# A change to a kernel

A Trainium2 kernel in raw Bass. Each change is traced through the code before it is run; then its result is given, and at the end why.

## The inputs

From the reference program:

~~~python
D_MODEL = 1024
BATCH = 1
SEQ = 512
DEPTH = 1
CHUNK = 64
EPS = 1e-6
ROPE_THETA = 10000.0
N_BRANCH = 3
D_BRANCH = 1024
MLSTM_HEADS = 4
MLSTM_HD = 256
D_MLSTM = MLSTM_HEADS * MLSTM_HD
CONV_W = 4
MLSTM_F_BIAS = 3.0
DSA_HEADS = 8
DSA_HD = 128
D_DSA = DSA_HEADS * DSA_HD
IDX_HEADS = 8
IDX_HD = 64
DSA_TOPK = 256
Q_BLOCK = 128
N_MEM = 256
MEM_HEADS = 4
MEM_HD = 256
D_MEM = MEM_HEADS * MEM_HD
SPLITS = (2 * D_MLSTM, D_MLSTM, 2 * MLSTM_HEADS, D_MLSTM, D_MLSTM,
          D_DSA, D_DSA, D_DSA, D_DSA, IDX_HEADS * IDX_HD, IDX_HD, IDX_HEADS,
          D_MEM, D_MEM, N_BRANCH * D_MODEL)
D_IN = (2 * D_MLSTM + D_MLSTM + 2 * MLSTM_HEADS + D_MLSTM + D_MLSTM
        + 4 * D_DSA + IDX_HEADS * IDX_HD + IDX_HD + IDX_HEADS
        + 2 * D_MEM + N_BRANCH * D_MODEL)
kernel_name = 'hybrid_mlstm_dsa_memxattn_block'
_drawn_inputs = setup_inputs
def setup_inputs(seed: int = 0) -> dict:
    key = jax.random.key(seed)
    ks = jax.random.split(key, 18)
    f32 = jnp.float32
    nrm = lambda k, shape, scale: jax.random.normal(k, shape, f32) * scale
    gain = lambda k, shape: 1.0 + 0.02 * jax.random.normal(k, shape, f32)
    x = jax.random.normal(ks[0], (BATCH, SEQ, D_MODEL), f32)
    mem = jax.random.normal(ks[1], (BATCH, N_MEM, D_MODEL), f32)
    offsets = jax.random.randint(ks[2], (BATCH, 1), 0, 1024, dtype=jnp.int32)
    positions = offsets + jnp.arange(SEQ, dtype=jnp.int32)[None, :]
    gate_off = jnp.array([0.0, MLSTM_F_BIAS], f32)[None, :, None]
    return {
        'x': x,
        'mem': mem,
        'positions': positions,
        'norm_g': gain(ks[3], (DEPTH, D_MODEL)),
        'mem_norm_g': gain(ks[4], (DEPTH, D_MODEL)),
        'w_in': nrm(ks[5], (DEPTH, D_MODEL, D_IN), D_MODEL ** -0.5),
        'conv_w': nrm(ks[6], (DEPTH, CONV_W, 2 * D_MLSTM), CONV_W ** -0.5),
        'conv_b': nrm(ks[7], (DEPTH, 2 * D_MLSTM), 0.01),
        'mlstm_gate_b': gate_off + nrm(ks[8], (DEPTH, 2, MLSTM_HEADS), 0.1),
        'mlstm_norm_g': gain(ks[9], (DEPTH, MLSTM_HEADS, MLSTM_HD)),
        'dsa_q_norm_g': gain(ks[10], (DEPTH, DSA_HD)),
        'dsa_k_norm_g': gain(ks[11], (DEPTH, DSA_HD)),
        'mem_q_norm_g': gain(ks[12], (DEPTH, MEM_HD)),
        'mem_k_norm_g': gain(ks[13], (DEPTH, MEM_HD)),
        'w_mem_kv': nrm(ks[14], (DEPTH, D_MODEL, 2 * D_MEM), D_MODEL ** -0.5),
        'w_branch': nrm(ks[15], (DEPTH, N_BRANCH, D_BRANCH, D_MODEL), D_BRANCH ** -0.5),
        'w_out': nrm(ks[16], (DEPTH, D_MODEL, D_MODEL), D_MODEL ** -0.5),
    }
def setup_inputs(seed=0):
    import zlib
    import numpy as np
    out = dict(_drawn_inputs(seed))
    spreads = {}
    factors = {'norm_g': 6.448,
     'mem_norm_g': 8.0,
     'conv_b': 8.0,
     'mlstm_norm_g': 8.0,
     'dsa_q_norm_g': 8.0,
     'dsa_k_norm_g': 8.0,
     'mem_q_norm_g': 8.0,
     'mem_k_norm_g': 8.0}
    for name, (base, spread) in spreads.items():
        noise = np.random.default_rng([zlib.crc32(name.encode()), seed]).standard_normal(out[name].shape)
        drawn = base * np.exp(spread * noise) if base else spread * noise
        out[name] = __import__('jax').numpy.asarray(drawn.astype(out[name].dtype))
    for name, factor in factors.items():
        out[name] = (out[name] * factor).astype(out[name].dtype)
    return out
~~~

## The kernel

This version passes the check below. Parts that the changes do not touch are left out, as marked.

~~~python
from contextlib import ExitStack
import numpy as np
import concourse.bass as bass
from concourse import mybir
F32 = mybir.dt.float32
F32R = mybir.dt.float32r
I32 = mybir.dt.int32
ALU = mybir.AluOpType
ACT = mybir.ActivationFunctionType
AX = mybir.AxisListType.X
P = 128
S = 512
D = 1024
TT = S // P
KT = D // P
KH = KT // 2
MEM = 256
MT = MEM // P
CONV = 4
X_TILES = (1, 2, 3, 0)
# ... lines 21 to 27 stand in the diff
M_HEADS, M_HD = 4, 256
TOPK = 128
EPS = 1e-6
ARENA = 9472
P_BLOCKS = 13
# ... lines 33 to 44 left out
I_COLS = I_HD + I_HEADS + 2 * A_HEADS
# ... lines 46 to 71 left out
KV_PANEL, IDX_PANEL = (0, 1, 2, 4), 3
# ... lines 73 to 82 left out
class Steps:
    def __init__(self, eng, sem):
        self.eng, self.sem, self.n, self.turn, self.base, self.per = eng, sem, 0, None, 0, 0
# ... lines 86 to 94 left out
        self.turn, self.per, self.base, self.entered = turn, per, self.n - first * per, self.n
# ... lines 96 to 99 left out
        self.turn = None
def hybrid_block(nc, x, mem, positions, norm_g, mem_norm_g, w_in, conv_w, conv_b, mlstm_gate_b,
# ... lines 102 to 104 left out
    with ctx:
        def sb(name, shape, dt=F32):
            return ctx.enter_context(nc.sbuf_tensor(name, shape, dt))
        def sem(name):
            return ctx.enter_context(nc.semaphore(name))
# ... lines 110 to 112 left out
        w_hi = sb("w_hi", [P, 2, KH, S], F32R)
        w_lo = sb("w_lo", [P, 2, KH, S], F32R)
        y_hi = sb("y_hi", [P, KT, S], F32R)
        y_lo = sb("y_lo", [P, KT, S], F32R)
        yF = sb("yF", [P, KT * S])
# ... lines 118 to 123 left out
        cols = sb("cols", [P, 92])
        gqk = sb("gqk", [P, 2])
# ... lines 126 to 136 left out
        def rounded(name, at, n):
            return nc.alloc_sbuf_tensor_at(name, [P, n], F32R, offset=at)
        x_in = yF[:, :].rearrange("p (t n) -> p t n", t=TT)
        mem_in = merged[:, 0:MT * D].rearrange("p (t n) -> p t n", t=MT)
        g_row = arena[:, 0:D]
        memg_rows = arena[0:KT, D:D + P]
        memg_col = cols[:, 0:KT]
        x_sc = arena[:, 2 * D:4 * D].rearrange("p (b n) -> p b n", b=2)
        junk = arena[:, 4 * D:5 * D]
        idx2_raw = arena[:, 8 * D - KT * I_COLS:8 * D].rearrange("p (k n) -> p k n", k=KT)
        vec_rows = arena[0:92, 5 * D:5 * D + P]
        gain_rows = arena[:, 7 * D + P:7 * D + 3 * P]
        y_flat = [y[:, :, :].rearrange("p k n -> p (k n)") for y in (y_hi, y_lo)]
# ... lines 150 to 156 stand in the diff
        ang = arena[:, 6 * D:6 * D + 256]
        turns = arena[:, 6 * D + 256:6 * D + 512]
        cosd = arena[:, 6 * D + 512:6 * D + 768].rearrange("p (t n) -> p t n", t=TT)
        sind = arena[:, 6 * D + 768:7 * D].rearrange("p (t n) -> p t n", t=TT)
        invf = arena[:, 7 * D:7 * D + 64]
        pos_i = small[:, 0:4].bitcast(I32)
# ... lines 163 to 222 left out
        scratch = small2[0:1, 48:52]
        banks = [ctx.enter_context(nc.psum_tensor(f"proj{b}", [P, S], F32)) for b in range(4)]
        att = [ctx.enter_context(nc.psum_tensor(f"att{b}", [P, S], F32)) for b in range(4)]
        x_landed = [sem(f"x_landed{t}") for t in range(TT)]
        mem_landed = [sem(f"mem_landed{n}") for n in range(2 * MT)]
        g_landed, memg_landed, memg_turned = sem("g_landed"), sem("memg_landed"), sem("memg_turned")
        memg_copied, mem_hi = sem("memg_copied"), sem("mem_hi")
        half_turned, half_hi, half_lo = sem("half_turned"), sem("half_hi"), sem("half_lo")
        piece_landed = [None if j in LAST_PIECES else sem(f"piece_landed{j}") for j in range(len(PIECES))]
        ident_set = sem("ident_set")
        small_landed, vec_landed, ang_landed = sem("small_landed"), sem("vec_landed"), sem("ang_landed")
        w_landed, idx2_landed = [sem("w_landed0"), sem("w_landed1")], sem("idx2_landed")
        w_hi_done, w_lo_done, w_used = sem("w_hi_done"), sem("w_lo_done"), sem("w_used")
        w_first_hi, w_first_lo = sem("w_first_hi"), sem("w_first_lo")
        idx2_hi_done, idx2_lo_done = sem("idx2_hi_done"), sem("idx2_lo_done")
        proj_done = [sem(f"proj_done{b}") for b in range(4)]
# ... lines 239 to 242 left out
        x_turned, xT_hi, xT_lo = sem("x_turned"), sem("xT_hi"), sem("xT_lo")
        vec_turned, vec_copied = sem("vec_turned"), sem("vec_copied")
        ang_ready, sincos, tabs32, tabs_ready = sem("ang_ready"), sem("sincos"), sem("tabs32"), sem("tabs_ready")
# ... lines 246 to 252 left out
        logits, relued, summed = sem("logits"), sem("relued"), sem("summed")
# ... lines 254 to 275 left out
        a_scale, a_hnd, a_turned, a_y, a_ozd = (sem("a_scale"), sem("a_hnd"), sem("a_turned"), sem("a_y"),
                                                sem("a_ozd"))
        g_merged, ones_set = sem("g_merged"), sem("ones_set")
        ys_hi, ys_lo = sem("ys_hi"), sem("ys_lo")
        x_again, out_sent = sem("x_again"), sem("out_sent")
# ... lines 281 to 286 stand in the diff
            return w[k0 * P:(k0 + KH) * P, bass.ds(c0, n)].rearrange("(k p) n -> p k n", p=P)
        wi, wkv, wo = w_in[0], w_mem_kv[0], w_out[0]
        wb = [w_branch[0, j] for j in range(3)]
        def turns_of(eng, steps, n, per, body):
            body(0, True, False)
# ... lines 292 to 299 left out
        def _(sp):
            def load(p, parts):
                for kh in range(2):
                    sp.wait_ge(w_lo_done, p * 2 + (kh - 1))
                    at = 0
                    for w, c0, n in parts:
                        sp.dma_start(w_raw[:, kh, :, at:at + n], w_cols(w, kh * KH, c0, n)).then_inc(w_landed[kh], 16)
                        at += n
            def load_half(p, w, c0, kh):
                sp.wait_ge(w_lo_done, p * 2 + kh - 1)
                sp.dma_start(w_raw[:, kh], w_cols(w, kh * KH, c0, 512)).then_inc(w_landed[kh], 16)
            def load_x(tiles):
                for t in tiles:
                    sp.dma_start(x_in[:, t], x[0, t * P:(t + 1) * P, :]).then_inc(x_landed[t], 16)
            def load_mem(n):
                m, half = half_tile(n)
                at = slice(half * 512, (half + 1) * 512)
                sp.dma_start(mem_in[:, m, at], mem[0, m * P:(m + 1) * P, at]).then_inc(mem_landed[n], 16)
            def load_piece(j, c0):
                kh, k0, k1 = PIECES[j]
                sp.dma_start(w_raw[:, kh, k0:k1, :], wkv[(kh * KH + k0) * P:(kh * KH + k1) * P, c0:c0 + 512]
                             .rearrange("(k p) n -> p k n", p=P))\
# ... lines 322 to 344 stand in the diff
                sp.dma_start(vec_rows[80:88, :], mlstm_norm_g[0].rearrange("h (b n) -> (h b) n", n=P)).then_inc(vec_landed, 16)
                sp.dma_start(vec_rows[88:90, :], mem_q_norm_g[0].rearrange("(b n) -> b n", n=P)).then_inc(vec_landed, 16)
                sp.dma_start(vec_rows[90:92, :], mem_k_norm_g[0].rearrange("(b n) -> b n", n=P)).then_inc(vec_landed, 16)
                sp.dma_start(gain_rows[:, 0:P], dsa_q_norm_g.partition_broadcast(P)).then_inc(small_landed, 16)
                sp.dma_start(gain_rows[:, P:2 * P], dsa_k_norm_g.partition_broadcast(P)).then_inc(small_landed, 16)
                sp.dma_start(gate_b, mlstm_gate_b[0].rearrange("k h -> h k")).then_inc(small_landed, 16)
            load(IDX_PANEL, [(wi, C_QI, 512)])
            load(KV_PANEL[3], [(wkv, 3 * 512, 512)])
            with sp.Fori(0, M_HEADS) as h:
                load(h + MS[0], [(wi, h * M_HD + C_QM, M_HD), (wi, h * M_HD + C_ZM, M_HD)])
            with sp.Fori(0, B_HEADS) as h:
                load(h * 2 + BS[0], [(wi, h * P + (C_QB + c * D), P) for c in range(3)])
                load(h * 2 + (BS[0] + 1), [(wi, h * P + C_ZB, P), (wi, h * P + (C_GATE + 2 * D), P), (wb[2], h * P, P)])
            with sp.Fori(0, A_HEADS) as h:
# ... lines 359 to 365 left out
            sp.wait_ge(ys_lo, 3 * KT)
            for t in range(TT):
                sp.dma_start(x_in[:, t], x[0, t * P:(t + 1) * P, :]).then_inc(x_again, 16)
            with sp.Fori(0, 2) as c:
                load(c + OUT[0], [(wo, c * 512, 512)])
            for c in range(2):
                for t in range(TT):
                    sp.wait_ge(bank_empty[t], OUT[2][t] + c + 1)
                    sp.dma_start(out[0, t * P:(t + 1) * P, c * 512:(c + 1) * 512],
                                 x_in[:, t, c * 512:(c + 1) * 512]).then_inc(out_sent, 16)
            sp.wait_ge(out_sent, 16 * 2 * TT)
        @block.tensor
        def _(pe):
            mm, turn = nc.tensor.matmul, nc.tensor.transpose
# ... lines 380 to 391 left out
            def panel(p, blocks, hooks=None):
                hooks = hooks or {}
                slot = 0
                for kh in range(2):
                    pe.wait_ge(w_lo_done, p * 2 + (kh + 1))
                    for n, (b, used, lhs, rhs, width, before) in enumerate(blocks):
# ... lines 398 to 406 left out
                        if kh == 1:
                            ins.then_inc(proj_done[b], 1)
                        elif n == len(blocks) - 1:
                            ins.then_inc(w_used, 1)
            def w_as_lhs(c0):
                return lambda kh: [lambda k, k0, w=w: w[:, kh, k, c0:c0 + P] for w in (w_hi, w_lo)]
            def w_as_rhs(n):
                return lambda kh: [lambda k, k0, w=w: w[:, kh, k, 0:n] for w in (w_hi, w_lo)]
            def tokens(pair, t):
                return lambda kh: [lambda k, k0, w=w: w[:, k0 + k, t * P:(t + 1) * P] for w in pair]
            def all_tokens(pair):
                return lambda kh: [lambda k, k0, w=w: w[:, k0 + k, :] for w in pair]
            hT, yT = (hT_hi, hT_lo), (y_hi, y_lo)
            def y_split(times):
                return [(ys_lo, (times - 1) * KT + (kh + 1) * KH) for kh in range(2)]
            def turn_tile(n):
                tile, half = half_tile(n)
                if n < 2 * MT:
                    pe.wait_ge(mem_landed[n], 16)
                else:
                    pe.wait_ge(x_scaled, tile - MT + 1)
                if n in (2, 3):
                    pe.wait_ge(xT_lo, n - 1)
# ... lines 430 to 440 stand in the diff
            def vector_transposes():
                pe.wait_ge(vec_landed, 16 * 5)
                pe.wait_ge(xT_lo, 9)
                turn(att[2][:, 0:92], vec_rows, ident[0:92, 0:92]).then_inc(vec_turned, 1)
            def ki_transposes():
                pe.wait_ge(bank_empty[NARROW_BANK], 2)
                pe.wait_ge(xT_lo, 10)
                for t in range(TT):
                    ins = turn(att[3][:, t * I_COLS:(t + 1) * I_COLS], kiF[:, t * P:(t + 1) * P],
                               ident[0:I_COLS, 0:I_COLS])
                ins.then_inc(ki_turned, 1)
            def gates_to_rows():
                pe.wait_ge(gates_copied, 1)
                pe.wait_ge(xT_lo, 12)
# ... lines 455 to 459 left out
            def k_transposes():
                pe.wait_ge(k_low, 1)
                pe.wait_ge(gates_read, 1)
                pe.wait_ge(vec_copied, 1)
# ... lines 464 to 479 left out
            def logit(u):
# ... lines 481 to 489 left out
                mm(att[u % 3][:, 0:n], q, idxT[6][:, 0:n], start=True, stop=False)
                mm(att[u % 3][:, 0:n], q, idxT[7][:, 0:n], start=False, stop=True).then_inc(logits, 1)
            def some(call, lo, hi):
                return [lambda u=u: call(u) for u in range(lo, hi)]
            memT = (memT_hi, memT_lo)
            def kv_panel(i, hooks, by_piece=(None, None)):
                p = KV_PANEL[i]
                for kh in range(2):
                    if by_piece[kh] is None:
                        pe.wait_ge(w_lo_done, 2 * p + kh + 1)
                    for m in range(MT):
                        slot = 2 * kh + m
                        for hook in hooks.get(slot, ()):
                            hook()
# ... lines 504 to 513 stand in the diff
                            ins.then_inc(proj_done[b], 1)
                        elif m == MT - 1:
                            ins.then_inc(w_used, 1)
            def warm(n):
                for _ in range(n):
                    turn(att[3][:, 0:P], ident[:, :], ident[:, :])
            pe.wait_ge(ident_set, 1)
            warm(WARM_TURNS[0])
            pe.wait_ge(memg_landed, 16)
# ... lines 523 to 531 stand in the diff
            vector_transposes()
            pe.wait_ge(idx2_lo_done, 1)
            pe.wait_ge(bank_empty[NARROW_BANK], 1)
            for kh in range(2):
                pe.wait_ge(xT_lo, 11 + kh)
                ins = products(banks[NARROW_BANK][0:I_COLS, :],
                               [lambda k, k0, w=w: w[:, k0 + k, :] for w in (idx2_hi, idx2_lo)],
                               all_tokens(hT)(kh), kh * KH, kh == 0, kh == 1)
            ins.then_inc(proj_done[NARROW_BANK], 1)
            idx_mid = {(1, 0): [ki_transposes], (1, 1): [gates_to_rows],
                       (3, 1): some(logit, 2, 4) + some(q_transposes, 2, 3)}
            idx_before = {(2, 1): [k_transposes], (3, 0): some(q_transposes, 0, 2), (3, 1): some(logit, 0, 2)}
            for t in range(1, TT):
                b = IDX_BANKS[t]
                for kh in range(2):
                    pe.wait_ge(w_lo_done, 2 * IDX_PANEL + kh + 1)
# ... lines 548 to 553 left out
                    if kh == 1:
                        ins.then_inc(proj_done[b], 1)
                    elif t == TT - 1:
                        ins.then_inc(w_used, 1)
# ... lines 558 to 676 left out
            def a_spread_max(h):
# ... lines 678 to 681 left out
                mm(att[0][:, :], pick[:, 0, :], maxrow, start=True, stop=True).then_inc(a_spread, 1)
# ... lines 683 to 745 left out
        def _(act):
            A_ = nc.scalar.activation
            steps = Steps(act, act_step)
            def split_hi(p, kh, loads, n, before=None):
                act.wait_ge(w_landed[kh], loads * 16)
                if kh == 1 and before is not None:
                    act.wait_ge(proj_done[before[0]], before[1])
                elif kh == 0 and not (isinstance(p, int) and p == 0):
                    act.wait_ge(w_used, p)
                A_(w_hi[:, kh, :, 0:n], w_raw[:, kh, :, 0:n], ACT.Copy).then_inc(w_hi_done, 1)
            def split_y(src, tiles=range(KT)):
                for k in tiles:
                    A_(y_hi[:, k, :], src[:, k * S:(k + 1) * S], ACT.Copy).then_inc(ys_hi, 1)
            def square(i):
                if i < MT:
                    act.wait_ge(mem_landed[i], 16)
                    act.wait_ge(mem_landed[MT + i], 16)
                else:
                    act.wait_ge(x_landed[X_TILES[i - MT]], 16)
                if i:
                    act.wait_ge(x_ssq, i)
                src = mem_in[:, i] if i < MT else x_in[:, X_TILES[i - MT]]
                A_(junk, src, ACT.Square, accum_out=xss[:, i:i + 1]).then_inc(x_ssq, 1)
            def mem_high(n):
# ... lines 770 to 786 stand in the diff
                act.wait_ge(x_turned, n + 1)
                i, half = half_tile(n)
                c = X_TILES[i - MT]
                A_(hT_hi[:, half * 4:half * 4 + 4, c * P:(c + 1) * P],
                   att[TURN_BANK[n]][:, :].rearrange("p (k n) -> p k n", k=4), ACT.Copy).then_inc(xT_hi, 1)
            def piece_high(j):
                kh, k0, k1 = PIECES[j]
                if j in LAST_PIECES:
                    act.wait_ge(w_landed[kh], LAST_PIECES[j])
                else:
                    act.wait_ge(piece_landed[j], 16)
                if j == 6:
                    act.wait_ge(w_used, 1)
                A_(w_hi[:, kh, k0:k1, :], w_raw[:, kh, k0:k1, :], ACT.Copy)\
                    .then_inc(w_hi_done if j in LAST_PIECES else w_first_hi, 1)
# ... lines 802 to 808 left out
            def kv_evac(i, m):
                b = 2 * (i % 2) + m
                act.wait_ge(proj_done[b], KV_BANK_USES[i] + 1)
                if i == 0:
                    act.wait_ge(x_rstd, m + 1)
                if i < 2:
                    A_(km_raw[:, m * D + i * 512:m * D + (i + 1) * 512], banks[b][:, :], ACT.Copy, scale=xrs[:, m:m + 1])\
                        .then_inc(bank_empty[b], 1)
                else:
                    if i == 2 and m == 0:
                        act.wait_ge(x_turned, 12)
# ... lines 820 to 843 stand in the diff
            square(1)
            split_hi(1, 1, 2, 512, (1, 1))
            kv_evac(0, 0)
# ... lines 847 to 852 stand in the diff
            square(3)
# ... lines 854 to 862 stand in the diff
            A_(idx2_hi, idx2_raw, ACT.Copy).then_inc(idx2_hi_done, 1)
            high(10)
# ... lines 865 to 879 stand in the diff
                    .then_inc(q_high, 1)
            def idx_copy(f):
                n = (2, 3, 4, 5, 6, 7, 0, 1)[f]
                act.wait_ge(idx_turned, n + 1)
                A_(idxT[f], att[(3, 0, 3, 3, 3, 3, 1, 2)[f]][:, :], ACT.Copy).then_inc(idx_copied, 1)
            def gate_copies():
                act.wait_ge(ki_turned, 1)
                k4 = att[3][:, 0:TT * I_COLS].rearrange("p (t n) -> p t n", t=TT)
                A_(wi8, k4[:, :, I_HD:I_HD + I_HEADS], ACT.Copy, scale=float(np.float32(I_HEADS ** -0.5)))
                A_(ifr, k4[:, :, I_HD + I_HEADS:I_COLS], ACT.Copy).then_inc(gates_copied, 1)
            def k_highs():
                act.wait_ge(ki_rotated, 1)
                for d in range(2):
                    ins = A_(k_pair[:, :, 0, d].bitcast(F32R), ki_rot, ACT.Copy)
                ins.then_inc(k_high, 1)
            def relus(lo, hi):
# ... lines 896 to 904 stand in the diff
                km_square(n)
            k_highs()
            km_square(7)
            act.wait_ge(gate_abs, 1)
            steps.then(A_(rows[:, 3], rows[:, 2], ACT.Exp, scale=-1.0))
# ... lines 910 to 916 left out
            split_hi(KV_PANEL[3], 0, 5, 512)
# ... lines 918 to 939 left out
            def m_evac(h, first):
                for e in range(2):
                    act.wait_ge(proj_done[e], h + (MS[2][e] + 1))
                    if first and e == 0:
                        act.wait_ge(vec_copied, 2)
# ... lines 945 to 948 left out
                for e in range(2):
                    b = 2 + e
                    act.wait_ge(proj_done[b], h + (MS[2][b] + 1))
                    if not first and e == 0:
                        act.wait_ge(m_y, h * 2)
                    A_(m_zs[:, e, :], banks[b][:, :], ACT.Silu).then_inc(bank_empty[b], 1)
            def m_body(h, first, last):
                p = h + MS[0]
                split_hi(p, 1, h * 2 + (MS[1] + 2), 512, (3, h + MS[2][3]))
                if first:
                    for g in range(M_HEADS):
                        act.wait_ge(km_turned, g + 1)
                        A_(kmT[:, g, :], att[g][:, :], ACT.Copy).then_inc(km_ready, 1)
# ... lines 962 to 980 left out
            def b_raw_copies(h, first):
                for t in range(TT):
                    act.wait_ge(proj_done[t], h * (2, 2, 2, 1)[t] + (BS[2][t] + 1))
# ... lines 984 to 988 left out
                    A_(b_raw[:, t, :], banks[t][:, 0:384], ACT.Copy).then_inc(bank_empty[t], 1)
                    if first and t == 1:
                        act.wait_ge(m_y, 2 * M_HEADS)
                        act.wait_ge(xT_lo, 2 * (TT + MT))
# ... lines 993 to 995 left out
            def b_values_high(h):
                act.wait_ge(bank_empty[3], h + (BS[2][3] + 1))
                A_(b_vh, b_raw[:, :, 2 * P:3 * P], ACT.Copy).then_inc(b_vhigh, 1)
# ... lines 999 to 1005 left out
            def b_body(h, first, last):
# ... lines 1007 to 1024 left out
                act.wait_ge(proj_done[0], h * 2 + (BS[2][0] + 2))
                if not first:
                    act.wait_ge(b_y, h)
                A_(b_zs, banks[0][:, :], ACT.Silu).then_inc(bank_empty[0], 1)
                act.wait_ge(proj_done[1], h * 2 + (BS[2][1] + 2))
# ... lines 1030 to 1035 left out
                A_(b_kT[0][:, :], att[1][:, :], ACT.Copy).then_inc(b_khigh, 1)
            turns_of(act, steps, B_HEADS, 0, b_body)
            def a_norm(h):
# ... lines 1039 to 1044 left out
                for t in range(TT):
                    A_(a_hn[:, t, :], att[t][:, 0:A_HD], ACT.Copy, scale=a_s[:, t:t + 1]).then_inc(a_hnd, 1)
# ... lines 1047 to 1054 left out
            def a_weights_high(h):
                for s in range(TT):
                    act.wait_ge(a_atd, h * 4 + (s + 1))
                    at = slice(st_off(s), st_off(s + 1))
                    A_(a_ath[:, at], a_at[:, at], ACT.Copy).then_inc(a_athigh, 1)
            def a_body(h, first, last):
# ... lines 1061 to 1076 left out
                for b in range(4):
                    src = (a_qT if b < 2 else a_kT)[:, b % 2, :]
                    dst = a_qh[:, b * S:(b + 1) * S] if b < 2 else a_kh[b - 2][:, :]
                    A_(dst, src, ACT.Copy).then_inc(a_qkhigh, 1)
# ... lines 1081 to 1085 left out
                for e in range(2):
                    act.wait_ge(proj_done[e], h * 3 + (AS[2][e] + 2))
                    A_(a_o[:, e, :], banks[e][:, :], ACT.Sigmoid).then_inc(bank_empty[e], 1)
                for e in range(2):
                    act.wait_ge(proj_done[2 + e], h * 3 + (AS[2][2 + e] + 2))
                    A_(a_oz[:, e, :], banks[2 + e][:, :], ACT.Silu).then_inc(bank_empty[2 + e], 1)
# ... lines 1092 to 1094 left out
                for t in range(TT):
                    act.wait_ge(proj_done[t], h * 3 + (AS[2][t] + 3))
                    A_(a_vh[:, t, 0:A_HD], banks[t][:, 0:A_HD], ACT.Copy).then_inc(a_vhigh, 1)
            turns_of(act, steps, A_HEADS, 0, a_body)
            def gates(sec, j, n):
                for b in range(2):
                    act.wait_ge(proj_done[b], j + (sec[2][b] + 1))
                    if not (isinstance(n, int) and n == 0):
                        act.wait_ge(g_merged, n * 2 + (b - 1))
                    A_(sig[:, b], banks[b][:, :], ACT.Sigmoid).then_inc(bank_empty[b], 1)
# ... lines 1105 to 1118 left out
            def split_branch_a():
                act.wait_ge(a_y, 2 * A_HEADS)
                act.wait_ge(proj_done[3], GA[2][3])
                split_y(yF)
            def split_merged():
                act.wait_ge(g_merged, 14)
                act.wait_ge(proj_done[3], OUT[2][3])
# ... lines 1126 to 1136 left out
        def _(dve):
# ... lines 1138 to 1140 left out
            def split_lo(p, kh, n):
                dve.wait_ge(w_hi_done, p * 2 + (kh + 1))
                V.tensor_tensor(w_lo[:, kh, :, 0:n], w_raw[:, kh, :, 0:n], w_hi[:, kh, :, 0:n].bitcast(F32),
                                ALU.subtract).then_inc(w_lo_done, 1)
            def split_y(src, times, tiles=range(KT)):
                for k in tiles:
                    dve.wait_ge(ys_hi, (times - 1) * KT + k + 1)
                    V.tensor_tensor(y_lo[:, k, :], src[:, k * S:(k + 1) * S], y_hi[:, k, :].bitcast(F32),
                                    ALU.subtract).then_inc(ys_lo, 1)
            V.memset(ones[:, :], 1.0)
            V.memset(minus_half[:, :], -0.5).then_inc(consts, 1)
            def variance(i):
                dve.wait_ge(x_ssq, i + 1)
                V.tensor_scalar(xss[:, i:i + 1], xss[:, i:i + 1], 1.0 / D, EPS, ALU.mult, ALU.add).then_inc(x_var, 1)
            def x_scale(i):
                dve.wait_ge(x_rstd, i + 1)
                if i == MT:
                    dve.wait_ge(g_landed, 16)
                if i >= MT + 2:
                    dve.wait_ge(x_turned, 2 * (i - 1))
                V.scalar_tensor_tensor(x_sc[:, i % 2, :], x_in[:, X_TILES[i - MT]], xrs[:, i:i + 1], g_row,
# ... lines 1162 to 1178 stand in the diff
            def low(n):
                dve.wait_ge(xT_hi, n + 1 - 2 * MT)
                i, half = half_tile(n)
                c = X_TILES[i - MT]
                at = (slice(None), slice(half * 4, half * 4 + 4), slice(c * P, (c + 1) * P))
                V.tensor_tensor(hT_lo[at], att[TURN_BANK[n]][:, :].rearrange("p (k n) -> p k n", k=4),
                                hT_hi[at].bitcast(F32), ALU.subtract).then_inc(xT_lo, 1)
            def piece_low(j):
                kh, k0, k1 = PIECES[j]
                if j in LAST_PIECES:
                    dve.wait_ge(w_hi_done, 1 + sorted(LAST_PIECES).index(j))
                elif j:
                    dve.wait_ge(w_first_hi, pieces_to(j) - 1)
                V.tensor_tensor(w_lo[:, kh, k0:k1, :], w_raw[:, kh, k0:k1, :], w_hi[:, kh, k0:k1, :].bitcast(F32),
                                ALU.subtract).then_inc(w_lo_done if j in LAST_PIECES else w_first_lo, 1)
            dve.wait_ge(memg_turned, 1)
            V.tensor_copy(memg_col, att[2][:, 0:KT]).then_inc(memg_copied, 1)
            dve.wait_ge(memg_copied, 1)
            dve.wait_ge(piece_landed[0], 16)
            then(V.tensor_copy(w_hi[:, 0, 0:1, :], w_raw[:, 0, 0:1, :]))
# ... lines 1199 to 1241 stand in the diff
            then(V.tensor_tensor(ang3, invf.unsqueeze(1).to_broadcast([P, TT, 64]),
                                 pos_f.unsqueeze(2).to_broadcast([P, TT, 64]), ALU.mult))
            then(V.tensor_scalar(turns, ang, INV_2PI, ROUNDER, ALU.mult, ALU.add))
            then(V.tensor_scalar(turns, turns, -ROUNDER, None, ALU.add))
            for part in (TWO_PI_HI, TWO_PI_MID, TWO_PI_LO):
                then(V.scalar_tensor_tensor(ang, turns, -part, ang, ALU.mult, ALU.add))
            then(V.tensor_scalar(turns, ang, float(np.pi / 2), float(-2 * np.pi), ALU.is_gt, ALU.mult))
# ... lines 1249 to 1254 stand in the diff
                V.tensor_scalar(kss, kss, 1.0 / M_HD, EPS, ALU.mult, ALU.add).then_inc(km_var, 1)
            def km_norm():
                dve.wait_ge(km_rstd, 1)
                km3 = km_raw.rearrange("p (g n) -> p g n", n=M_HD)
                V.tensor_tensor(km3, km3, krs.unsqueeze(2).to_broadcast([P, MT * M_HEADS, M_HD]),
                                ALU.mult).then_inc(km_normed, 1)
            dve.wait_ge(sincos, 2)
            for src, src32 in ((cosd, cos32), (sind, sin32)):
                for half in range(2):
                    V.tensor_copy(src32[:, :, half * 32:(half + 1) * 32],
# ... lines 1265 to 1276 left out
            def rotate_queries(t):
                b = IDX_BANKS[t]
                dve.wait_ge(proj_done[b], IDX_BANK_USES[t] + 1)
# ... lines 1280 to 1285 left out
            def q_lows(t):
                dve.wait_ge(q_high, t + 1)
                V.tensor_tensor(q_pair[t][:, :, 1], qi_rot[:, t].rearrange("p (h n) -> p h n", h=I_HEADS),
                                q_pair[t][:, :, 0], ALU.subtract).then_inc(q_low, 1)
# ... lines 1290 to 1311 left out
            def gate_scans():
                dve.wait_ge(gate_ln, 1)
                then(V.scalar_tensor_tensor(rows[:, 1], rows[:, 1], 0.0, rows[:, 3], ALU.min, ALU.subtract))
                then(V.memset(rows[:, 2], 1.0))
                then(V.tensor_tensor_scan(rows[:, 3], rows[:, 2], rows[:, 1], 0.0, ALU.mult, ALU.add))
                then(V.tensor_tensor(rows[:, 0], rows[:, 0], rows[:, 3], ALU.subtract))
                then(V.tensor_tensor_scan(maxrow, rows[:, 0], rows[:, 0], 0.0, ALU.max, ALU.max))
                V.tensor_tensor(rows[:, 1], rows[:, 3], maxrow, ALU.add).then_inc(gate_rows, 1)
            def sums(lo, hi):
                for u in range(lo, hi):
# ... lines 1322 to 1328 stand in the diff
                        V.scalar_tensor_tensor(acc, r, wi8[:, t, h:h + 1], acc, ALU.mult, ALU.add).then_inc(summed, 1)
                    dve.wait_ge(summed, u + 1)
                    if h == I_HEADS - 1:
                        then(V.memset(score[0:64, off(t) + t * P + 64:off(t + 1)], NEG))
            rotate_keys()
# ... lines 1334 to 1341 left out
            split_lo(KV_PANEL[3], 0, 512)
# ... lines 1343 to 1376 left out
            def m_probs(h):
                for g in range(2):
                    dve.wait_ge(m_pturned, h * 2 + (g + 1))
                    V.tensor_copy(m_pT[:, :, g * 2 * P:(g + 1) * 2 * P],
                                  att[3 - 3 * g][:, :].rearrange("p (m n) -> p m n", m=MT)).then_inc(m_pcopied, 1)
# ... lines 1382 to 1437 left out
            def b_probs(h):
                for t in range(TT):
# ... lines 1440 to 1442 left out
                    V.tensor_tensor(pl, att[(t + 2) % 4][:, 0:(t + 1) * P].rearrange("p (s n) -> p s n", n=P),
                                    ph.bitcast(F32), ALU.subtract).then_inc(b_pcopied, 1)
            def b_finish(h):
                dve.wait_ge(b_out, h + 1)
                dve.wait_ge(bank_empty[0], h * 2 + (BS[2][0] + 2))
                V.tensor_tensor(yF[:, bass.ds(h * S, S)], att[2][:, :], b_zs, ALU.mult).then_inc(b_y, 1)
# ... lines 1449 to 1549 left out
            def a_body(h, first, last):
# ... lines 1551 to 1585 left out
                for s in range(TT):
                    dve.wait_ge(a_athigh, h * 4 + (s + 1))
                    at = slice(st_off(s), st_off(s + 1))
# ... lines 1589 to 1690 left out
def kernel(**inputs):
# ... lines 1692 to 1697 left out
    half = B_HD // 2
# ... lines 1699 to 1709 left out
~~~

## The check

Each version is built for the chip and then run in the instruction-level simulator with its race detector on. The run must end, and the outputs must be finite and agree with the reference within bounds. A version can fail by a data race, a semaphore race, a deadlock, NaN or inf, wrong values, a read of memory that it has not written, or a refusal by the build. The simulator fills memory that was never written with NaN and refuses most reads of bytes that still belong to an earlier tile.

## Change 1, to the kernel above

~~~diff
--- before.py
+++ after.py
@@ -21,7 +21,9 @@
 TURN_BANK = (0, 1, 0, 1, 2, 3, 0, 1, 2, 3, 0, 1)
 PIECES = ((0, 0, 1), (0, 1, 2), (0, 2, 3), (0, 3, 4), (1, 0, 2), (1, 2, 4), (0, 0, 2), (0, 2, 4))
 LAST_PIECES = {3: 16, 5: 16, 7: 32}
-WARM_TURNS = (8, 10)
+RELUS = 4
+FIRST_BANKS = ((0, 1), (2, 3))
+WARM_TURNS = (8, 7)
 A_HEADS, A_HD = 4, 256
 B_HEADS, B_HD = 8, 128
 I_HEADS, I_HD = 8, 64
@@ -150,7 +152,7 @@
         memT_hi, memT_lo = [y[:, 0:KT * MEM].rearrange("p (k n) -> p k n", k=KT) for y in y_flat]
         idx2_hi, idx2_lo = [y[:, KT * MEM:KT * (MEM + I_COLS)].rearrange("p (k n) -> p k n", k=KT) for y in y_flat]
         idxT = [y[:, KT * MEM + f * S:KT * MEM + (f + 1) * S] for y in y_flat for f in range(4)]
-        relu = yF[:, 2048:3072].rearrange("p (b n) -> p b n", b=2)
+        relu = yF[:, 0:2048].rearrange("p (b n) -> p b n", b=RELUS)
         cos32 = yF[:, 3072:3328].rearrange("p (t n) -> p t n", t=TT)
         sin32 = yF[:, 3328:3584].rearrange("p (t n) -> p t n", t=TT)
         ki_rot = yF[:, 3584:3840].rearrange("p (t n) -> p t n", t=TT)
@@ -281,6 +283,8 @@
         block = ctx.enter_context(nc.Block())
         def pieces_to(j):
             return sum(1 for i in range(j + 1) if i not in LAST_PIECES)
+        def turn_bank(n, k):
+            return att[FIRST_BANKS[n][k // 2] if n < MT else TURN_BANK[n]]
         def half_tile(n):
             return (n % 2, n // 2) if n < 2 * MT else (n // 2, n % 2)
         def w_cols(w, k0, c0, n):
@@ -322,23 +326,27 @@
                     .then_inc(w_landed[kh] if j in LAST_PIECES else piece_landed[j], 16)
             load_mem(0)
             load_piece(0, 0)
+            load_mem(1)
             load_piece(1, 0)
             load_piece(2, 0)
             load_piece(3, 0)
+            load_mem(2)
+            load_mem(3)
             load_piece(4, 0)
             load_piece(5, 0)
             sp.wait_ge(w_lo_done, 1)
             load_piece(6, 512)
             load_piece(7, 512)
             load_half(KV_PANEL[1], wkv, 512, 1)
+            with nc.allow_non_contiguous_dma(reason="a few columns of vectors"):
+                sp.dma_start(pos_i, pos_cols).then_inc(ang_landed, 16)
+                sp.dma_start(invf, inv_freq.partition_broadcast(P)).then_inc(ang_landed, 16)
             load_half(KV_PANEL[2], wkv, 2 * 512, 0)
             sp.dma_start(g_row, norm_g.partition_broadcast(P)).then_inc(g_landed, 16)
             load_x(X_TILES[:1])
             load_half(KV_PANEL[2], wkv, 2 * 512, 1)
             load_x(X_TILES[1:])
             with nc.allow_non_contiguous_dma(reason="a few columns of vectors"):
-                sp.dma_start(pos_i, pos_cols).then_inc(ang_landed, 16)
-                sp.dma_start(invf, inv_freq.partition_broadcast(P)).then_inc(ang_landed, 16)
                 sp.dma_start(idx2_raw, w_idx2).then_inc(idx2_landed, 16)
                 sp.dma_start(vec_rows[0:64, :], conv_w[0].rearrange("j (b n) -> (j b) n", n=P)).then_inc(vec_landed, 16)
                 sp.dma_start(vec_rows[64:80, :], conv_b[0].rearrange("(b n) -> b n", n=P)).then_inc(vec_landed, 16)
@@ -430,11 +438,11 @@
                 if n >= 6:
                     pe.wait_ge(xT_lo, n - 3)
                 if n == 1:
-                    pe.wait_ge(xT_lo, 1)
+                    pe.wait_ge(memg_copied, 1)
                 for k in range(4):
-                    if n == 0 and k == 2:
+                    if n < MT and k == 2:
                         ins.then_inc(half_turned, 1)
-                    ins = turn(att[1 if n == 0 and k >= 2 else TURN_BANK[n]][:, k * P:(k + 1) * P],
+                    ins = turn(turn_bank(n, k)[:, k * P:(k + 1) * P],
                                (mem_in[:, tile] if n < 2 * MT else x_sc[:, tile % 2])
                                [:, (half * 4 + k) * P:(half * 4 + k + 1) * P], ident[:, :])
                 ins.then_inc(x_turned, 1)
@@ -504,10 +512,6 @@
                         b = 2 * (i % 2) + m
                         if kh == 0:
                             pe.wait_ge(bank_empty[b], KV_BANK_USES[i])
-                        if i == 0 and slot == 0:
-                            pe.wait_ge(half_lo, 1)
-                        elif i == 0:
-                            pe.wait_ge(xT_lo, slot + 1)
                         ins = products(banks[b][:, :], tokens(memT, m)(kh), w_as_rhs(512)(kh), kh * KH, kh == 0, kh == 1,
                                        by_piece[kh] if m == 0 else None, hooks.get(slot + 0.5, ()))
                         if kh == 1:
@@ -523,9 +527,23 @@
             turn(att[2][:, 0:KT], memg_rows, ident[0:KT, 0:KT]).then_inc(memg_turned, 1)
             turn_tile(0)
             warm(WARM_TURNS[1])
-            kv_panel(0, {0.5: some(turn_tile, 1, 3), 1.5: some(turn_tile, 3, 4)},
-                     ([[(w_first_lo, 1)], [(w_first_lo, 2)], [(w_first_lo, 3), (xT_lo, 1)], [(w_lo_done, 1)]],
-                      [[(w_first_lo, 4)], [], [(w_lo_done, 2)], []]))
+            def first_products(m, k0, k1, waits):
+                for k in range(k0, k1):
+                    for wait in waits.get(k, ()):
+                        pe.wait_ge(*wait)
+                    for j, (a, b) in enumerate(((0, 0), (0, 1), (1, 0))):
+                        ins = mm(banks[m][:, :], memT[a][:, k, m * P:(m + 1) * P], (w_hi, w_lo)[b][:, k // KH, k % KH, :],
+                                 start=(k == 0 and j == 0), stop=(k == KT - 1 and j == 2))
+                return ins
+            turn_tile(1)
+            first_products(0, 0, 2, {0: [(w_first_lo, 1), (half_lo, 1)], 1: [(w_first_lo, 2)]})
+            first_products(1, 0, 2, {0: [(half_lo, 2)]})
+            turn_tile(2)
+            first_products(0, 2, 4, {2: [(w_first_lo, 3), (xT_lo, 1)], 3: [(w_lo_done, 1)]})
+            turn_tile(3)
+            first_products(1, 2, 4, {2: [(xT_lo, 2)]}).then_inc(w_used, 1)
+            first_products(0, 4, 8, {4: [(w_first_lo, 4), (xT_lo, 3)], 6: [(w_lo_done, 2)]}).then_inc(proj_done[0], 1)
+            first_products(1, 4, 8, {4: [(xT_lo, 4)]}).then_inc(proj_done[1], 1)
             kv_panel(1, {}, ([[(w_first_lo, 5)], [], [(w_lo_done, 3)], []], None))
             kv_panel(2, {1: some(turn_tile, 4, 6), 2: some(turn_tile, 6, 8), 3: some(turn_tile, 8, 10),
                          3.5: some(turn_tile, 10, 12)})
@@ -770,17 +788,16 @@
                 i, half = half_tile(n)
                 if n == 0:
                     act.wait_ge(memg_copied, 1)
-                if n == 0:
-                    act.wait_ge(half_turned, 1)
+                if n < MT:
+                    act.wait_ge(half_turned, n + 1)
                 else:
                     act.wait_ge(x_turned, n + 1)
                 for k in range(4):
                     kk = half * 4 + k
-                    if n == 0 and k == 2:
+                    if n < MT and k == 2:
                         ins.then_inc(half_hi, 1)
-                        act.wait_ge(x_turned, 1)
-                    ins = A_(memT_hi[:, kk, i * P:(i + 1) * P],
-                             att[1 if n == 0 and k >= 2 else TURN_BANK[n]][:, k * P:(k + 1) * P], ACT.Copy,
+                        act.wait_ge(x_turned, n + 1)
+                    ins = A_(memT_hi[:, kk, i * P:(i + 1) * P], turn_bank(n, k)[:, k * P:(k + 1) * P], ACT.Copy,
                              scale=memg_col[:, kk:kk + 1])
                 ins.then_inc(mem_hi, 1)
             def high(n):
@@ -820,24 +837,15 @@
                     A_(vm[:, m, (i - 2) * 512:(i - 1) * 512], banks[b][:, :], ACT.Copy, scale=xrs[:, m:m + 1])\
                         .then_inc(bank_empty[b], 1)
             act.dma_start(memg_rows, mem_norm_g[0].rearrange("(k n) -> k n", n=P)).then_inc(memg_landed, 16)
-            act.wait_ge(memg_landed, 16)
-            A_(scratch[:, 0:1], memg_rows[0:1, 0:1], ACT.Copy)
-            def load_mem(n):
-                m, half = half_tile(n)
-                at = slice(half * 512, (half + 1) * 512)
-                act.dma_start(mem_in[:, m, at], mem[0, m * P:(m + 1) * P, at]).then_inc(mem_landed[n], 16)
-            load_mem(1)
-            load_mem(2)
-            load_mem(3)
             mem_high(0)
             piece_high(1)
+            mem_high(1)
             piece_high(2)
-            mem_high(1)
             piece_high(3)
             mem_high(2)
             piece_high(4)
+            piece_high(5)
             mem_high(3)
-            piece_high(5)
             piece_high(6)
             piece_high(7)
             square(0)
@@ -847,6 +855,9 @@
             kv_evac(0, 1)
             split_hi(2, 0, 3, 512)
             square(2)
+            act.wait_ge(ang_ready, 1)
+            A_(sind.rearrange("p t n -> p (t n)"), ang, ACT.Sin).then_inc(sincos, 1)
+            A_(cosd.rearrange("p t n -> p (t n)"), turns, ACT.Sin).then_inc(sincos, 1)
             split_hi(2, 1, 3, 512, (3, 1))
             kv_evac(1, 0)
             kv_evac(1, 1)
@@ -854,9 +865,9 @@
             high(4)
             high(5)
             square(4)
+            square(5)
             high(6)
             high(7)
-            square(5)
             high(8)
             high(9)
             act.wait_ge(idx2_landed, 16)
@@ -865,15 +876,12 @@
             high(11)
             split_hi(IDX_PANEL, 0, 4, 512)
             kv_evac(2, 0)
+            split_hi(IDX_PANEL, 1, 4, 512, (1, 2))
             for n in range(4):
                 km_square(n)
-            split_hi(IDX_PANEL, 1, 4, 512, (1, 2))
             kv_evac(2, 1)
             act.wait_ge(proj_done[NARROW_BANK], 2)
             A_(kiF, banks[NARROW_BANK][0:I_COLS, :], ACT.Copy).then_inc(bank_empty[NARROW_BANK], 1)
-            act.wait_ge(ang_ready, 1)
-            A_(sind.rearrange("p t n -> p (t n)"), ang, ACT.Sin).then_inc(sincos, 1)
-            A_(cosd.rearrange("p t n -> p (t n)"), turns, ACT.Sin).then_inc(sincos, 1)
             def q_highs(t):
                 act.wait_ge(qi_rotated, t + 1)
                 A_(q_pair[t][:, :, 0].bitcast(F32R), qi_rot[:, t].rearrange("p (h n) -> p h n", h=I_HEADS), ACT.Copy)\
@@ -896,9 +904,9 @@
                 for u in range(lo, hi):
                     t = u // I_HEADS + 1
                     act.wait_ge(logits, u + 1)
-                    if u >= 2:
-                        act.wait_ge(summed, u - 1)
-                    A_(relu[:, u % 2, 0:(t + 1) * P], att[u % 3][:, 0:(t + 1) * P], ACT.Relu,
+                    if u >= RELUS:
+                        act.wait_ge(summed, u - RELUS + 1)
+                    A_(relu[:, u % RELUS, 0:(t + 1) * P], att[u % 3][:, 0:(t + 1) * P], ACT.Relu,
                        scale=I_HD ** -0.5).then_inc(relued, 1)
             gate_copies()
             for n in range(4, 7):
@@ -1162,17 +1170,17 @@
                                        ALU.mult, ALU.mult).then_inc(x_scaled, 1)
             def mem_low(n):
                 i, half = half_tile(n)
-                if n == 0:
-                    dve.wait_ge(half_hi, 1)
+                if n < MT:
+                    dve.wait_ge(half_hi, n + 1)
                 else:
                     dve.wait_ge(mem_hi, n + 1)
                 for k in range(4):
                     kk = half * 4 + k
-                    if n == 0 and k == 2:
+                    if n < MT and k == 2:
                         ins.then_inc(half_lo, 1)
-                        dve.wait_ge(mem_hi, 1)
+                        dve.wait_ge(mem_hi, n + 1)
                     ins = V.scalar_tensor_tensor(memT_lo[:, kk, i * P:(i + 1) * P],
-                                                 att[1 if n == 0 and k >= 2 else TURN_BANK[n]][:, k * P:(k + 1) * P],
+                                                 turn_bank(n, k)[:, k * P:(k + 1) * P],
                                                  memg_col[:, kk:kk + 1],
                                                  memT_hi[:, kk, i * P:(i + 1) * P].bitcast(F32), ALU.mult, ALU.subtract)
                 ins.then_inc(xT_lo, 1)
@@ -1199,43 +1207,18 @@
             piece_low(0)
             mem_low(0)
             piece_low(1)
+            mem_low(1)
             piece_low(2)
-            mem_low(1)
             piece_low(3)
             mem_low(2)
             piece_low(4)
+            piece_low(5)
             mem_low(3)
-            piece_low(5)
             piece_low(6)
             piece_low(7)
             variance(0)
             variance(1)
             split_lo(1, 1, 512)
-            split_lo(2, 0, 512)
-            variance(2)
-            x_scale(2)
-            split_lo(2, 1, 512)
-            variance(3)
-            x_scale(3)
-            low(4)
-            low(5)
-            variance(4)
-            x_scale(4)
-            low(6)
-            low(7)
-            variance(5)
-            x_scale(5)
-            low(8)
-            low(9)
-            dve.wait_ge(idx2_hi_done, 1)
-            V.tensor_tensor(idx2_lo, idx2_raw, idx2_hi.bitcast(F32), ALU.subtract).then_inc(idx2_lo_done, 1)
-            low(10)
-            low(11)
-            split_lo(IDX_PANEL, 0, 512)
-            dve.wait_ge(vec_turned, 1)
-            V.tensor_copy(cols[:, :], att[2][:, 0:92]).then_inc(vec_copied, 1)
-            dve.wait_ge(vec_copied, 1)
-            V.tensor_tensor(gqk[:, :], cols[:, 88:90], cols[:, 90:92], ALU.mult).then_inc(vec_copied, 1)
             dve.wait_ge(ang_landed, 16 * 2)
             then(V.tensor_copy(pos_f, pos_i))
             ang3 = ang.rearrange("p (t n) -> p t n", t=TT)
@@ -1249,6 +1232,31 @@
             then(V.scalar_tensor_tensor(turns, ang, float(np.pi / 2), turns, ALU.add, ALU.add))
             V.tensor_scalar(ang, ang, PI_IN, -PI_IN, ALU.min, ALU.max)
             V.tensor_scalar(turns, turns, PI_IN, -PI_IN, ALU.min, ALU.max).then_inc(ang_ready, 1)
+            split_lo(2, 0, 512)
+            variance(2)
+            x_scale(2)
+            split_lo(2, 1, 512)
+            variance(3)
+            x_scale(3)
+            low(4)
+            variance(4)
+            low(5)
+            x_scale(4)
+            variance(5)
+            low(6)
+            low(7)
+            x_scale(5)
+            low(8)
+            low(9)
+            dve.wait_ge(idx2_hi_done, 1)
+            V.tensor_tensor(idx2_lo, idx2_raw, idx2_hi.bitcast(F32), ALU.subtract).then_inc(idx2_lo_done, 1)
+            low(10)
+            low(11)
+            split_lo(IDX_PANEL, 0, 512)
+            dve.wait_ge(vec_turned, 1)
+            V.tensor_copy(cols[:, :], att[2][:, 0:92]).then_inc(vec_copied, 1)
+            dve.wait_ge(vec_copied, 1)
+            V.tensor_tensor(gqk[:, :], cols[:, 88:90], cols[:, 90:92], ALU.mult).then_inc(vec_copied, 1)
             split_lo(IDX_PANEL, 1, 512)
             def km_variance():
                 dve.wait_ge(km_squared, 8)
@@ -1322,7 +1330,7 @@
                     t, h = u // I_HEADS + 1, u % I_HEADS
                     acc = score[:, off(t):off(t + 1)]
                     dve.wait_ge(relued, u + 1)
-                    r = relu[:, u % 2, 0:(t + 1) * P]
+                    r = relu[:, u % RELUS, 0:(t + 1) * P]
                     if h == 0:
                         V.tensor_scalar(acc, r, wi8[:, t, 0:1], None, ALU.mult).then_inc(summed, 1)
                     else:
~~~

### Trace

1. Hunks in order.
- Constants: `RELUS`, `FIRST_BANKS`, and `WARM_TURNS` 10→7.
- `relu`: yF[2048:3072] (2 slots) to yF[0:2048] (4 slots).
- `turn_bank`: tile 0 on att[0]/att[1], tile 1 on att[2]/att[3].
- SP: the `mem` loads all move here; `pos_i` and `invf` load earlier.
- `turn_tile`: n=1 waits `memg_copied`; `half_turned` is raised for n=0,1.
- `kv_panel`: the i==0 waits go; `first_products` replaces panel 0 on banks[0] and banks[1].
- `mem_high`, `mem_low`: halves for n=0,1.
- ACT: scratch copy and mem DMAs go; pieces reordered; Sin, `square(5)` and `split_hi(IDX_PANEL, 1)` come earlier.
- `relus`, `sums`: modulo 4.
- DVE: same piece order; the angle chain comes before `split_lo(2, 0)`; `variance(4)` and `variance(5)` come earlier.

2. First transposes, PSUM. n=0 writes att[0] for k=0,1 and att[1] for k=2,3; n=1 writes att[2], then att[3]. att[2] still holds the gain transpose that DVE copies with `V.tensor_copy(memg_col, att[2][:, 0:KT]).then_inc(memg_copied, 1)`. Does tile 1 overwrite it too early? `if n == 1: pe.wait_ge(memg_copied, 1)` orders the write after that read. att[3] has only had warm turns, which are PE writes; the Trainium skill's TensorE page says matmuls start and complete in program order. Closed.

3. Bank conflicts between readers. `half_turned` rises on the k=1 transpose, so at value n+1 ACT reads the first bank while PE writes the second. ACT raises `half_hi` on its k=1 copy and then waits `x_turned` n+1 for the second bank; DVE reads the first at `half_hi` n+1 and the second only at `mem_hi` n+1. Three engines, each on its own bank. For n=2, PE rewrites att[0] after `xT_lo` 1, when DVE has finished tile 0 in both banks. For n=3, att[1] is rewritten after `xT_lo` 2. n=4 and n=5 return to att[2] and att[3], behind the `(xT_lo, 4)` already waited for in program order. No two engines share a bank here.

4. Counts of the three half semaphores. Each gains one for n=0 and one for n=1, each from a single engine in order. Waits for 1 and 2 match. `ins` exists at k==2 because k=0,1 ran.

5. `first_products` by hand. `half_tile`: n=0 is tile 0, k 0-3; n=1 is tile 1, k 0-3; n=2 is tile 0, k 4-7; n=3 is tile 1, k 4-7. m=0, k=0,1 wait `w_first_lo` 1 and 2 and `half_lo` 1. m=1, k=0,1 wait `half_lo` 2. k=2 and 3 wait `w_first_lo` 3 (piece 2) and `w_lo_done` 1 (piece 3), with `xT_lo` 1 or 2. k=4 waits `w_first_lo` 4 (piece 4); k=6 waits `w_lo_done` 2 (piece 5); `xT_lo` is 3, then 4. Every operand is covered, and memT and w are F32R as before. `start` falls on k=0, j=0 of each bank and `stop` on k=7, j=2; the groups interleave between different banks, so neither start clears the other's bits. The three products are hi·hi, hi·lo and lo·hi.

6. Release of w. `w_used` rises on m=1, k=3, after every first-half product; `piece_high(6)` waits 1. `proj_done[1]` follows all of the second half, and `split_hi(1, 1, 2, 512, (1, 1))` waits for it. SP's `w_lo_done` 1 before `load_piece(6)` still means `piece_low(0..3)` are finished on in-order DVE. Closed.

7. Cycle in the start-up? DVE goes low0, mem0, low1, mem1, low2, low3, mem2, low4, low5, mem3. PE's turn 2 follows `half_lo` 2 (mem1); turn 3 follows `w_lo_done` 1 (low3); mem3 needs turn 3. ACT runs the same order with no wait on a later DVE step. Pieces 0-5 and mem loads on SP wait for nothing. The removed ACT wait on `memg_landed` leaves PE's own `pe.wait_ge(memg_landed, 16)` before reading `memg_rows`. No cycle.

8. Angle chain. SP issues `pos_i` and `invf` after `load_half(KV_PANEL[1], wkv, 512, 1)`, which needs `w_lo_done` 2. DVE waits `ang_landed` 32, both DMAs in full, after `split_lo(1, 1, 512)`. ACT then waits `ang_ready` before `split_hi(2, 1)`. Nothing in the chain needs that later split. The arena ranges: ang, turns, cosd, sind 6144-7168; invf 7168-7232; gain rows 7296-7552; idx2_raw 7552-8192; junk 4096-5120; vec_rows from 5120. Disjoint. The places of `km_raw`, `pos_f` and others are left out.

9. An order that the old Sin position may have supplied: cos32 at yF[3072:3328] lies on x tile 3, read by ACT's `square(4)`. `sincos` now fires before that square. Does DVE overwrite it unordered? `variance(4)` waits `x_ssq` 5, which is `square(4)` complete, and DVE's cos32 copies come later. x tile 3 is also read by `x_scale(4)` on DVE itself, with `x_scaled`, PE transposes and the `low` waits in between. It closes on `dve.wait_ge(x_ssq, i + 1)`.

10. Moved variances. DVE's `variance(4)` before `low(5)` needs `square(4)`, which ACT runs after `high(5)`; that needs turn 5, which needs only `x_scaled` 1. `square(5)` waits `x_ssq` 5 and its x tile. `x_scale(4)` waits `x_turned` 6; turns 4 and 5 need `x_scaled` 1. `variance(5)` needs `x_ssq` 6, now directly available. `x_scale(5)` waits `x_turned` 8; turns 6 and 7 need `x_scaled` 2 and `xT_lo` 3 and 4. No cycle. The producer of `x_rstd` is left out.

11. `split_hi(IDX_PANEL, 1, 4, 512, (1, 2))` before `km_square(0..3)`: `w_landed[1]` 64 comes once `w_lo_done` 6 (panel 2, second half) lets SP load; `proj_done[1]` 2 is panel 2's result. PE reaches that without `km_square`. Closed on the printed lines.

12. relu ring. u=4 waits `summed` 1, the sum of u=0, the last user of slot 0. u=13 waits `summed` 10, the sum of u=9 in slot 1. The last, u=23, waits 20, which is u=19 in slot 3. DVE reads the same `u % RELUS` after `relued` u+1. Width is at most 512, so 4 × 512 fits 0:2048. PE's wait for att[u % 3] is in lines left out; the change does not touch it.

13. Who else owns yF[0:2048]? x tiles 0 and 1: read by `square(5)`, `square(2)` on ACT and by `x_scale(5)`, `x_scale(2)` on DVE. Those reads precede `x_scaled`, the transposes and ACT's `high` waits on `x_turned`, so the first relu is behind them. Of the printed yF names, cos32 starts at 3072. Where `qi_rot` lies is left out. The mLSTM result later writes yF; the write itself is left out, so nothing more can be read from it.

14. Weighing. No fault is met in the printed lines; the start-up counts, banks and orders all agree. The riskiest new access is relu on yF[0:2048], closed against x by the `x_scaled` → transposes → `x_turned` chain and against itself by `act.wait_ge(summed, u - RELUS + 1)`; the remaining doubt is a left-out alias there or in the arena. The forecast is a pass.

Verdict before the run: it passes the check (chance of passing: 79 in 100).

### Result

The version passed the check. It also gave the right result on a Trainium2 chip.

## Why change 1 passed

A near version failed with a data race:

~~~text
RaceCondition: Single-core race (core 0)
READ(yF) without proper synchronization with prior op WRITE(yF) which is Activation instruction #87, but this READ is only synchronized with Activation instructions through #84.
Prior Instruction I-4233 : ACT Activation wait:S[summed]>=5 out=[dt.float32@yF_set:[[4096, 128], [1, 384]]] in=[dt.float32@att2_set:[[512, 128], [1, 384]], 0, 0.125, 0] func=ActivationFunctionType.Relu  update:S[relued]++1
[cut]
~~~

From that version to this one:

~~~diff
--- before.py
+++ after.py
@@ -1331,5 +1331,5 @@
                     acc = score[:, off(t):off(t + 1)]
                     dve.wait_ge(relued, u + 1)
-                    r = relu[:, u % 2, 0:(t + 1) * P]
+                    r = relu[:, u % RELUS, 0:(t + 1) * P]
                     if h == 0:
                         V.tensor_scalar(acc, r, wi8[:, t, 0:1], None, ALU.mult).then_inc(summed, 1)
~~~

The ring could most easily break between its writer and its reader. ACT writes `relu[:, u % RELUS, ...]` and reuses a slot only after `act.wait_ge(summed, u - RELUS + 1)`. That wait proves the sum of u-4 is done, so it protects a slot only if sum u-4 was its last reader. DVE's `r = relu[:, u % RELUS, 0:(t + 1) * P]` makes that so: u=8 takes slot 0, whose last reader is u=4, and waits for `summed` 5.

The near version differs only in that line, reading `relu[:, u % 2, ...]`. Its message shows the Relu waiting for `S[summed]>=5` with 384 columns and att2. That is u=8 (t=2, 8 % 3 = 2), writing slot 0.

With `u % 2`, sum 6 also reads slot 0, but `summed` 5 covers only sums 0 to 4. The message names the write, not the read's instruction; the read is likely that of u=6, which waits only for `relued` 7 while u=8 raises it to 9. Besides the race, u=2 would read slot 0 while its data lay in slot 2; a run of the near version on a chip is not run.

The rule, that writer and reader index the ring alike and the release wait names the slot's last reader, comes from the code; the message confirms the unordered pair.

The trace in hindsight. Step 12 decided it: it recounts u=4, 13 and 23 (`summed` 1, 10, 20) and ties the DVE read to the same `u % RELUS`, the very line that the near version lacks.

One slip, in step 1: "The `mem` loads all move here". `load_mem(0)` already stood in the SP queue; three loads, 1 to 3, moved from ACT.

Steps 8, 10, 12 and 13 leave points on left-out lines: the places of `km_raw`, `pos_f` and `qi_rot`, the producer of `x_rstd`, PE's wait before `att[u % 3]`, and the mLSTM write. The pass settles that none of these broke the check, and the chip run gave the right result.

To carry over. When a ring between two engines grows, check that the write index, the read index and the release wait all use the new depth, by finding the last reader of one reused slot and the count that proves it done.
